# A change to a kernel

A Trainium2 kernel in raw Bass. Each change is traced through the code before it is run; then its result is given, and at the end why.

## The inputs

From the reference program:

~~~python
D_MODEL = 1024
BATCH = 1
SEQ = 256
DEPTH = 2
GRID_W = 64
CTX_LEN = 256
RET_HEADS = 4
RET_QK_HEAD = 128
RET_V_HEAD = 256
RET_QK_WIDTH = RET_HEADS * RET_QK_HEAD
RET_V_WIDTH = RET_HEADS * RET_V_HEAD
CONV_WIDTH = 1024
CONV_TAPS = 3
D_FF = 2816
CHUNK = 128
N_MOD = 9
ROPE_BASE = 10000.0
NORM_EPS = 1e-6
IN_SECTIONS = (RET_QK_WIDTH, RET_V_WIDTH, RET_QK_WIDTH, RET_V_WIDTH, CONV_WIDTH, CONV_WIDTH, CONV_WIDTH, D_MODEL, D_MODEL)
IN_WIDTH = 2 * RET_QK_WIDTH + 2 * RET_V_WIDTH + 3 * CONV_WIDTH + 2 * D_MODEL
KV_WIDTH = RET_QK_WIDTH + RET_V_WIDTH
kernel_name = "hybrid_retention_shortconv_macaron_dit"
_drawn_inputs = setup_inputs
def setup_inputs(seed: int = 0) -> dict:
    key = jax.random.key(seed)
    ks = jax.random.split(key, 20)
    def nrm(k, shape, scale=1.0):
        return jax.random.normal(k, shape, jnp.float32) * scale
    base_decay = jnp.log1p(-jnp.power(2.0, -5.0 - jnp.arange(RET_HEADS, dtype=jnp.float32)))
    return {
        "x": nrm(ks[0], (BATCH, SEQ, D_MODEL)),
        "c": nrm(ks[1], (BATCH, D_MODEL)),
        "ctx": nrm(ks[2], (BATCH, CTX_LEN, D_MODEL)),
        "c_ctx": nrm(ks[3], (D_MODEL,)),
        "norm_w": 1.0 + nrm(ks[4], (DEPTH, 3, D_MODEL), 0.05),
        "w_mod": nrm(ks[5], (DEPTH, D_MODEL, N_MOD * D_MODEL), 0.3 * D_MODEL ** -0.5),
        "b_mod": nrm(ks[6], (DEPTH, N_MOD * D_MODEL), 0.02),
        "ffn1_w_up": nrm(ks[7], (DEPTH, D_MODEL, 2 * D_FF), D_MODEL ** -0.5),
        "ffn1_w_down": nrm(ks[8], (DEPTH, D_FF, D_MODEL), D_FF ** -0.5),
        "w_in": nrm(ks[9], (DEPTH, D_MODEL, IN_WIDTH), D_MODEL ** -0.5),
        "ret_log_decay": base_decay[None, None, :] * (1.0 + nrm(ks[10], (DEPTH, 2, RET_HEADS), 0.05)),
        "conv_w": nrm(ks[11], (DEPTH, CONV_TAPS, CONV_WIDTH), CONV_TAPS ** -0.5),
        "w_ret_out": nrm(ks[12], (DEPTH, RET_V_WIDTH, D_MODEL), RET_V_WIDTH ** -0.5),
        "w_conv_out": nrm(ks[13], (DEPTH, CONV_WIDTH, D_MODEL), CONV_WIDTH ** -0.5),
        "w_out": nrm(ks[14], (DEPTH, D_MODEL, D_MODEL), D_MODEL ** -0.5),
        "ffn2_w_up": nrm(ks[15], (DEPTH, D_MODEL, 2 * D_FF), D_MODEL ** -0.5),
        "ffn2_w_down": nrm(ks[16], (DEPTH, D_FF, D_MODEL), D_FF ** -0.5),
        "final_norm_w": 1.0 + nrm(ks[17], (D_MODEL,), 0.05),
    }
def setup_inputs(seed=0):
    import zlib
    import numpy as np
    out = dict(_drawn_inputs(seed))
    spreads = {}
    factors = {'c_ctx': 3.007, 'norm_w': 2.982}
    for name, (base, spread) in spreads.items():
        noise = np.random.default_rng([zlib.crc32(name.encode()), seed]).standard_normal(out[name].shape)
        drawn = base * np.exp(spread * noise) if base else spread * noise
        out[name] = __import__('jax').numpy.asarray(drawn.astype(out[name].dtype))
    for name, factor in factors.items():
        out[name] = (out[name] * factor).astype(out[name].dtype)
    return out
~~~

## The kernel

This version passes the check below. Parts that the changes do not touch are left out, as marked.

~~~python
import math
from contextlib import ExitStack
import numpy as np
import concourse.bass as bass
from concourse import mybir
F32 = mybir.dt.float32
F32R = mybir.dt.float32r
ACT = mybir.ActivationFunctionType
ALU = mybir.AluOpType
AXX = mybir.AxisListType.X
P = 128
D = 1024
KT = D // P
NX = 256
NC = 256
DEPTH = 2
HEADS, DK, DV = 4, 128, 256
FF = 2816
JF = FF // P
# ... lines 20 to 22 left out
UW = 1024
# ... lines 24 to 30 left out
CK_ID, CK_COMB, CK_W = 0, 128, 132
# ... lines 32 to 64 left out
        self.bank, self.use = bank, use
class Stage:
    def __init__(self, kind, layer, T, which=0):
        self.kind, self.layer, self.T, self.which = kind, layer, T, which
# ... lines 69 to 76 left out
        self.stages = []
# ... lines 78 to 82 left out
    def acc(self, bank):
        self.uses[bank] += 1
        return Acc(bank, self.uses[bank])
# ... lines 86 to 101 left out
def plan():
    p = Plan()
    def stage(kind, layer, T, units, operands=0, which=0):
# ... lines 105 to 108 left out
        s.wide = kind not in ("k", "v", "down", "out") and T == NX
        if s.wide and kind in ("up", "q", "g", "conv", "gates"):
# ... lines 111 to 122 left out
    for layer in range(DEPTH):
# ... lines 124 to 160 left out
    for at, s in enumerate(p.stages):
        after = p.stages[at + 1] if at + 1 < len(p.stages) else None
# ... lines 163 to 169 left out
        elif s.kind in ("up", "k"):
# ... lines 171 to 220 left out
                s.acc.append(p.acc((5, 6, 7, 3)[c - 4] if s.wide else c % 4))
        elif s.kind in ("conv", "gates"):
            s.acc = []
# ... lines 224 to 231 stand in the diff
            if s.kind == "out":
                after.halves = [p.hn, p.hn + 1]
                p.hn += 2
        elif s.kind in ("down", "out"):
            pt = 3 if s.kind == "down" else 1
            s.split = 1 if s.kind == "down" else 2
# ... lines 238 to 253 left out
            s.half_acc = [[p.acc(7)], [p.acc(6)] * s.split]
            if s.split == 2:
                s.half_acc[0].append(p.acc(3))
# ... lines 257 to 264 left out
    for s in p.stages:
        rows = s.layer == DEPTH - 1 and s.T == NX
        for c in range(s.n):
# ... lines 268 to 270 left out
            slot = (u + (rows and s.kind in ("up", "down"))) % SLOTS
# ... lines 272 to 277 left out
            elif rows and s.kind == "down" and JF - 8 <= c < JF - 4:
# ... lines 279 to 283 left out
def build(nc, x, c, ctx_in, c_ctx, norm_w, w_mod, b_mod, up1, down1, w_in, log_decay, conv_w,
          w_ret, w_conv, w_out, up2, down2, final_w, keep_in, mix_in, out):
    pl = plan()
    stages = pl.stages
    es = ExitStack()
    cursor = [1152]
    def place(name, shape, dt=F32, at=None):
        size = 4 * int(np.prod(shape[1:]))
        if at is None:
            at = cursor[0]
            cursor[0] += (size + 31) // 32 * 32
# ... lines 295 to 300 stand in the diff
    Z = place("Z", [P, JF, 2, 512], F32R, zone)
    R = place("R", [P, KT, 2, 512], F32R, zone)
    CM = place("CM", [P, CM_W], F32, zone)
    G4 = place("G4", [P, 4, 512], F32, zone + 4 * CM_W)
# ... lines 305 to 311 left out
    ROT = place("ROT", [P, 2, HEADS, NX], F32, zone + 24576)
    KQH = place("KQH", [P, HEADS, 2, 512], F32R, zone + 32768 + 16384)
    KTT = place("KTT", [P, HEADS, 512], F32, zone + 65536)
    QTT = place("QTT", [P, HEADS, 512], F32, zone + 65536 + 8192)
# ... lines 316 to 321 left out
    XROWS = place("XROWS", [P, 4, D], F32, zone + 65536)
# ... lines 323 to 327 left out
    SQOUT = [place(f"SQOUT{t}", [P, D], F32, zone + 90112 + 4096 * t) for t in range(2)]
    S = place("S", [P, JF, 2, 512], F32, zone)
# ... lines 330 to 337 left out
    SQACC = place("SQACC", [P, 512])
    RB = place("RB", [P, 512])
    CV = place("CV", [P, 512])
    U = place("U", [P, 2, 258])
    MODACC = place("MODACC", [P, 2, UW])
# ... lines 343 to 346 left out
    CK = place("CK", [P, CK_W])
    ONES = place("ONES", [P, P])
    VT = place("VT", [P, 256])
    MODS = place("MODS", [P, DEPTH * SECTIONS, 2, KT])
# ... lines 351 to 354 left out
    LG = place("LG", [P, DEPTH * 2 * HEADS])
# ... lines 356 to 359 left out
    assert cursor[0] <= nc.sbuf_usable_end, cursor[0]
    with es:
        B = [es.enter_context(nc.psum_tensor(f"bank{i}", [P, 512], F32)) for i in range(8)]
        def sem(name):
            return es.enter_context(nc.semaphore(name))
        raw_landed = [sem(f"raw_landed{s}") for s in range(SLOTS + 5)]
        mod_landed = [sem(f"mod_landed{s}") for s in range(2)]
        drained = [sem(f"drained{b}") for b in range(8)]
        wm_landed = [sem(f"wm_landed{b}") for b in range(16)]
        c_landed, vec_landed, keep_landed, lg_landed, mixc_landed = (
            sem("c_landed"), sem("vec_landed"), sem("keep_landed"), sem("lg_landed"), sem("mixc_landed"))
# ... lines 371 to 378 stand in the diff
        hi_done, lo_done, unit_done, half_done, tail_added, high_added = (
            sem("hi_done"), sem("lo_done"), sem("unit_done"), sem("half_done"), sem("tail_added"), sem("high_added"))
        prod_done, ophi_done, oplo_done, mix_done = (
            sem("prod_done"), sem("ophi_done"), sem("oplo_done"), sem("mix_done"))
        sq_done, sqsum_done, ss_done, rb_done = (
            sem("sq_done"), sem("sqsum_done"), sem("ss_done"), sem("rb_done"))
        y_done, yhi_done, ylo_done, amul_done, gate_set = (
            sem("y_done"), sem("yhi_done"), sem("ylo_done"), sem("amul_done"), sem("gate_set"))
        rot_landed = [sem("k_swapped"), sem("q_swapped")]
        rope_part, rope_done = sem("rope_part"), sem("rope_done")
        kq_hi, kq_lo = sem("kq_hi"), sem("kq_lo")
        v_hi, v_lo, p_hi, p_lo = sem("v_hi"), sem("v_lo"), sem("p_hi"), sem("p_lo")
        exp_done, dec_part, dec_done = sem("exp_done"), sem("dec_part"), sem("dec_done")
        score_done, ov_done, osq_done, osum_done, on_done = (
            sem("score_done"), sem("ov_done"), sem("osq_done"), sem("osum_done"), sem("on_done"))
        hss_done, hrb_done = sem("hss_done"), sem("hrb_done")
        half_row_done, half_scaled, half_base_done = (
            sem("half_row_done"), sem("half_scaled"), sem("half_base_done"))
        mod_step, mod_fin, mod_spread, mods_ready = (
            sem("mod_step"), sem("mod_fin"), sem("mod_spread"), sem("mods_ready"))
        mod_summed = sem("mod_summed")
        small_set, vec_turned, x_turned = (
            sem("small_set"), sem("vec_turned"), sem("x_turned"))
        c_turned, sc_wide, wm_used, cols_done, mods0_done = (
            sem("c_turned"), sem("sc_wide"), sem("wm_used"), sem("cols_done"), sem("mods0_done"))
        x_summed, ctx_summed, x_rooted, x_inverse, diag_done, rb0_done = (
            sem("x_summed"), sem("ctx_summed"), sem("x_rooted"), sem("x_inverse"), sem("diag_done"), sem("rb0_done"))
        xn_done, full_done, y0_hi, y0_lo, scale_set = (
            sem("xn_done"), sem("full_done"), sem("y0_hi"), sem("y0_lo"), sem("scale_set"))
        pair_hi_done, pair_lo_done, y0_right = sem("pair_hi_done"), sem("pair_lo_done"), sem("y0_right")
        left_units, first_copied, first_gate, first_prod, keys_copied = (
            sem("left_units"), sem("first_copied"), sem("first_gate"), sem("first_prod"), sem("keys_copied"))
        pair_landed = [[sem(f"pair_landed{i}{g}") for g in range(4)] for i in range(2)]
        pair_next = [sem(f"pair_next{i}") for i in range(2)]
        left_done, right_done, out_stored = sem("left_done"), sem("right_done"), sem("out_stored")
# ... lines 414 to 416 left out
        def spare(tensor, j, n):
            return tensor[:, j:j + n, :, HALF:2 * HALF]
        def strip(slot, raw=False):
            home = (S if raw else Z) if slot < SLOTS + 4 else (XN if raw else Y)
            return home, (slot - SLOTS) % 4
        def weights(u, part):
# ... lines 423 to 426 left out
            return spare(home, 4 * e + 2 * part, 2)
# ... lines 428 to 437 left out
        def gate_row(r, c):
            return H[:, 4 * r + 2 * c:4 * r + 2 * c + 2, HALF:2 * HALF]
        def raw_weights(u):
            slot = pl.slot[u]
            if slot < SLOTS:
                return RAW[slot][:, 0:unit_words(u)]
# ... lines 444 to 450 stand in the diff
        TCOLS = (slice(0, P), slice(P, 2 * P))
        HCOLS = (slice(0, HALF), slice(HALF, 2 * HALF))
        def drain_wait(eng, acc):
            eng.wait_ge(drained[acc.bank], acc.use)
        def bank_wait(eng, acc):
            if acc.use > 1:
                eng.wait_ge(drained[acc.bank], acc.use - 1)
# ... lines 458 to 460 left out
        def v_half(half, tt):
            return V[:, tt, 512 * half:512 * half + 512].rearrange("p (a n) -> p a n", a=2)
        def unit_words(u):
            for s in stages:
                if s.u <= u < s.u + s.n:
                    short = s.kind == "down" and not s.rows and (u - s.u) % 3 == 2
# ... lines 467 to 470 left out
        def follows(s):
            return stages[stages.index(s) + 1]
# ... lines 473 to 475 left out
        def _(sp):
            def load(u, src):
                slot = pl.slot[u]
                if u in pl.spreads:
                    sp.wait_ge(mod_fin, 8 * (pl.spreads[u] - 1))
# ... lines 481 to 484 left out
                if pl.prior[u] is not None:
                    sp.wait_ge(unit_done, pl.prior[u] + 1)
                dst = raw_weights(u)
                if slot < SLOTS:
                    dst = dst.rearrange("p (k n) -> p k n", k=src.shape[1])
                else:
                    dst = dst.rearrange("p c a n -> p (c a) n")
# ... lines 492 to 497 left out
                sp.dma_start(dst, src).then_inc(raw_landed[slot], 16)
# ... lines 499 to 501 left out
            for t, src in enumerate((x[0], ctx_in[0])):
                sp.dma_start(XROWS[:, 2 * t:2 * t + 2, :], src.rearrange("(t p) d -> p t d", p=P)
                             ).then_inc(x_landed[t], 16)
                if t == 0:
                    sp.dma_start(CK[:], keep_in).then_inc(keep_landed, 16)
            for s in stages:
                if s.kind == "ada":
# ... lines 509 to 514 left out
                    def load_pair(i, ks):
                        v = wu.rearrange("(k p) n -> p k n", p=P)
                        sp.dma_start(RAWP[i][:, ks, :], v[:, ks, i * FF:i * FF + 2 * P]).then_inc((pair_next[i] if ks.start == 1 else pair_landed[i][ks.start // 2]), 16)
# ... lines 518 to 534 left out
                elif s.kind == "down":
# ... lines 536 to 539 left out
                elif s.kind in ("k", "q", "g", "out", "conv", "gates"):
                    wl = w_in[s.layer]
                    parts = {"k": [(wl, COL_K)], "q": [(wl, COL_Q)], "g": [(wl, COL_G)],
                             "conv": [(wl, COL_CC), (wl, COL_CX), (wl, COL_CB)],
                             "gates": [(wl, COL_GR), (wl, COL_GC), (w_ret[s.layer], 0), (w_conv[s.layer], 0)],
                             "out": [(w_out[s.layer], 0)]}[s.kind]
                    if s.kind == "conv":
                        r = stages[stages.index(s) - 2]
                        sp.wait_ge(ov_done, r.ov + r.nO * HEADS)
                    for cc in range(s.n):
                        if s.wide and s.kind == "conv" and cc == 12:
                            sp.wait_ge(gates_set, 2)
                            sp.wait_ge(ov_done, pl.ov)
                            for i in range(2):
                                sp.dma_start(MODACC[0:1, i, :], MR[:, KT * i:KT * i + KT]).then_inc(gate_rows, 16)
                            sp.dma_start(final_row, final_w.partition_broadcast(P).rearrange("p (j n) -> p j n", n=HALF)
                                         ).then_inc(final_landed, 16)
                        if s.wide and s.kind == "gates" and cc < 7:
                            sp.wait_ge(gate_rows, 32 + 16 * cc)
                            n = 2 ** cc
# ... lines 560 to 570 stand in the diff
                        sp.dma_start(out[0, t * P:(t + 1) * P, 0:512], TMP[:, 2 * t, :]).then_inc(out_stored, 16)
                    sp.wait_ge(out_stored, 64)
        @block.tensor
        def _(pe):
            mm = nc.tensor.matmul
            def block_mm(bank, u, kk, X, k, cols, first, end):
                hi, lo = wblock(u, 0, kk), wblock(u, 1, kk)
                mm(bank, hi, X[:, k, 0, cols], start=first, stop=False)
                mm(bank, hi, X[:, k, 1, cols], start=False, stop=False)
                return mm(bank, lo, X[:, k, 0, cols], start=False, stop=end)
            def wide_unit(u, bank, X, cols, operands):
                pe.wait_ge(hi_done, u + 1)
                for k in range(KT):
                    if operands is not None:
                        pe.wait_ge(oplo_done, operands + k + 1)
                    mm(halves2(bank[:]), wblock(u, 0, k), X[:, k, :, cols], start=(k == 0), stop=False)
# ... lines 587 to 590 left out
            def unit(s, cc, acc, X, k0=0, nk=KT, first=True, end=True, operands=None):
                u = s.u + cc
                if first:
                    bank_wait(pe, acc)
# ... lines 595 to 625 left out
            def first_four(s, after_out, between):
                for cc in range(3):
                    bank_wait(pe, s.acc[cc])
                pe.wait_ge(lo_done, s.u + 3)
                for h, cols in enumerate(HCOLS):
                    if h == 1:
                        for cc in range(3):
                            bank_wait(pe, s.second[cc])
# ... lines 634 to 637 left out
                    if h == 0:
                        bank_wait(pe, s.acc[3])
# ... lines 640 to 646 left out
            def last_half(s, tail, X, h, cols):
                acc = s.half_acc[h][0]
                bank_wait(pe, acc)
# ... lines 650 to 714 left out
            def turn_rows(out_s, t):
                for c, (src, ready) in enumerate(((SQACC, xn_left), (RB, xn_right))):
                    a = out_s.acc[2 * t + c]
                    pe.wait_ge(ready, t + 1)
                    drain_wait(pe, a)
                    for m in range(4):
                        ins = nc.tensor.transpose(B[a.bank][:, m * P:(m + 1) * P], src[:, m * P:(m + 1) * P], ident)
                    ins.then_inc(xn_turned, 1)
            def row_units(s, t, between=None):
# ... lines 724 to 727 left out
                for k in range(KT):
# ... lines 729 to 731 left out
                    for cc in range(4):
# ... lines 733 to 735 left out
                        first = k == 0 and (t == 0 or not joined)
# ... lines 737 to 755 left out
            ident = CK[:, CK_ID:CK_ID + P]
# ... lines 757 to 759 left out
            for s in stages:
# ... lines 761 to 860 left out
                elif s.kind in ("up", "k"):
                    before = stages[stages.index(s) - 1]
# ... lines 863 to 874 left out
                elif s.kind == "v":
                    for cc in range(8):
                        half, kp = cc // 4, cc % 4
                        u = s.u + cc
                        pe.wait_ge(lo_done, u + 1)
                        for kk in range(2):
                            k = 2 * kp + kk
                            for tt in range(4):
                                if k == 0:
                                    bank_wait(pe, s.acc[4 * half + tt])
# ... lines 885 to 889 left out
                elif s.kind == "ret":
# ... lines 891 to 898 left out
                    def scores(h):
                        for half in range(2):
                            acc = s.sc[h, half]
                            bank_wait(pe, acc)
# ... lines 903 to 906 left out
                        if not small:
                            bank_wait(pe, s.sc[h, 2])
# ... lines 909 to 912 left out
                    def outputs(h):
# ... lines 914 to 917 left out
                        for e in range(s.nO):
                            pe.wait_ge(p_lo, s.score + s.nP * h + 2 + e)
                            bank_wait(pe, s.pv[h, e])
# ... lines 921 to 930 left out
                    def head_sumsq(h):
                        pe.wait_ge(osum_done, s.hh + h + 1)
                        bank_wait(pe, s.hs[h])
                        mm(B[s.hs[h].bank][:, 0:T], ONES[:], TMP[:, 2 * (h % 2), 0:T], start=True, stop=True
                           ).then_inc(hss_done, 1)
                    g = follows(s)
# ... lines 937 to 958 left out
                elif s.kind in ("g", "conv"):
                    for cc in range(s.early if s.kind == "g" else 0, s.n):
                        unit(s, cc, s.acc[cc], Y)
                elif s.kind == "gates":
# ... lines 963 to 976 stand in the diff
                    else:
                        row_stage(s, Z, s.o - s.n)
                elif s.kind in ("down", "out"):
                    X, pt = (Z, 3) if s.kind == "down" else (M, 1)
                    nx = follows(s)
                    for n in range(KT - s.split):
                        for part in range(pt):
                            nk = min(KT, JF - KT * part)
                            ready = s.o - (JF if s.kind == "down" else KT) if n == 0 else None
                            unit(s, n * pt + part, s.acc[n], X, KT * part, nk, part == 0, part == pt - 1, ready)
                    tail = range(s.u + (KT - s.split) * pt, s.u + s.n)
                    if s.kind == "down":
# ... lines 989 to 991 left out
                    for h, cols in enumerate(HCOLS):
                        for i, u in enumerate(tail):
                            part, to = i % pt, i // pt
                            if part == 0 and (h == 0 or to == 0):
                                bank_wait(pe, s.half_acc[h][to])
                            bank = B[s.half_acc[h][to].bank][:, HCOLS[h * to]]
# ... lines 998 to 1010 left out
        def _(act):
            A = nc.scalar.activation
            split_at = [0]
            def split_upto(u):
                while split_at[0] <= min(u, last_u - 1):
# ... lines 1016 to 1018 left out
                    A(weights(v, 0), raw_weights(v), ACT.Copy).then_inc(hi_done, 1)
# ... lines 1020 to 1030 left out
            def square(s, n, h, acc):
# ... lines 1032 to 1036 left out
                if n == 0:
                    if follows(s).halves[0]:
                        act.wait_ge(ss_done, follows(s).halves[0])
                    dst = SQACC[:, cols]
                elif n == KT - 1:
                    dst = CV[:, cols]
                else:
                    if n > 2:
                        act.wait_ge(sqsum_done, s.add[n - 2, None])
                    dst = TMP[:, n % 2, cols]
                A(dst, H[:, n, cols], ACT.Square).then_inc(sq_done, 1)
            def root(s, h):
                cols, acc = HCOLS[h], s.ss_acc[h]
                act.wait_ge(ss_done, s.halves[h] + 1)
                A(RB[:, cols], B[4][:, 0:HALF], ACT.Sqrt, bias=EPST[:, 0:1], scale=1.0 / D).then_inc(drained[acc.bank], 1)
# ... lines 1052 to 1058 left out
            def upper_half(s, cc, dst):
                act.wait_ge(unit_done, s.u + cc + 1)
                A(dst, B[s.acc[cc].bank][:, HALF:2 * HALF], ACT.Copy).then_inc(half_copied, 1)
            def first_upper(s, cc, dst):
                act.wait_ge(left_units, 3 * s.border + cc + 1)
                A(dst[:, HCOLS[0]], B[s.acc[cc].bank][:, HALF:2 * HALF], ACT.Copy).then_inc(first_copied, 1)
                act.wait_ge(unit_done, s.u + cc + 1)
                A(dst[:, HCOLS[1]], B[s.second[cc].bank][:, HALF:2 * HALF], ACT.Copy).then_inc(first_copied, 1)
            def operand_hi(s, o, X, acc=None, product=None):
# ... lines 1068 to 1071 left out
                A(X[:, o - s.o, 0, s.cols], TMP[:, 2 + o % 2, s.cols], ACT.Copy).then_inc(ophi_done, 1)
            def row_square(r, t, c):
                n = 4 * r + 2 * t + c
                act.wait_ge(xrow_done, n + 1)
                if n:
                    act.wait_ge(xsq_done, n)
# ... lines 1078 to 1129 left out
            for s in stages:
# ... lines 1131 to 1286 left out
                elif s.kind == "k" or s.kind == "q":
# ... lines 1288 to 1290 left out
                    dst = KTT if s.kind == "k" else QTT
# ... lines 1292 to 1307 left out
                elif s.kind == "v":
# ... lines 1309 to 1311 left out
                    for cc in range(8):
# ... lines 1313 to 1327 left out
                        if cc % 4 == 3:
                            act.wait_ge(unit_done, s.u + cc + 1)
                            for tt in range(4):
                                b = s.acc[4 * (cc // 4) + tt].bank
                                A(VR[s.layer][cc // 4][:, :, tt, :], B[b][:].rearrange("p (a n) -> p a n", a=2), ACT.Copy
                                  ).then_inc(drained[b], 1)
                        if cc == 4:
                            value_hi(s, 0)
                elif s.kind == "ret":
                    def head_out(h):
                        for e in range(s.nO):
                            act.wait_ge(ov_done, s.ov + s.nO * h + e + 1)
                            A(O[:, 2 * h:2 * h + 2, e * NX:(e + 1) * NX],
                              B[s.pv[h, e].bank][:].rearrange("p (a b) -> p a b", a=2), ACT.Copy
                              ).then_inc(drained[s.pv[h, e].bank], 1)
# ... lines 1343 to 1348 left out
                    def head_root(h):
# ... lines 1350 to 1353 left out
                        A(RB[:, cols], B[b][:, cols], ACT.Sqrt, bias=EPST[:, 0:1], scale=1.0 / DV
                          ).then_inc(drained[b], 1)
                    def probs_hi(h):
                        for t in range(s.nP):
                            drain_wait(act, s.sc[h, t])
                            A(prob(1, h, t), prob(0, h, t), ACT.Copy).then_inc(p_hi, 1)
# ... lines 1360 to 1381 left out
                elif s.kind == "g":
                    for cc in range(s.n):
# ... lines 1384 to 1400 left out
                        else:
                            A(TMP[:, o % 2, cols], B[s.acc[cc].bank][:, cols], ACT.Silu
                              ).then_inc(drained[s.acc[cc].bank], 1)
# ... lines 1404 to 1406 left out
                elif s.kind == "conv":
                    for cc in range(s.n):
# ... lines 1409 to 1418 left out
                        elif role == 0:
# ... lines 1420 to 1422 left out
                            A(TMP[:, n % 2, cols], B[s.acc[cc].bank][:, cols], ACT.Copy
                              ).then_inc(drained[s.acc[cc].bank], 1)
# ... lines 1425 to 1428 left out
                    else:
                        operand_hi(s, s.o + KT - 1, C, s.acc[s.n - 1])
                elif s.kind == "gates":
# ... lines 1432 to 1442 stand in the diff
                            elif n:
                                act.wait_ge(mix_done, s.mix + 2 * (n - 1) + role - 1)
                            upper_half(s, cc, TMP[:, role, HALF:2 * HALF])
# ... lines 1446 to 1452 left out
                        elif role == 0:
# ... lines 1454 to 1456 left out
                            A(TMP[:, n % 2, cols], B[s.acc[cc].bank][:, cols], ACT.Sigmoid
                              ).then_inc(drained[s.acc[cc].bank], 1)
# ... lines 1459 to 1465 left out
                        elif role == 1:
# ... lines 1467 to 1469 left out
                            A(CV[:, cols], B[s.acc[cc].bank][:, cols], ACT.Sigmoid
                              ).then_inc(drained[s.acc[cc].bank], 1)
# ... lines 1472 to 1477 left out
        def _(dve):
# ... lines 1479 to 1586 left out
            def residual(s, n, acc, h=None, to=0):
                for cond in range(s.segs) if h is None else (h,):
                    cols = HCOLS[cond]
                    src = cols if h is None else HCOLS[to]
                    ins = V_.scalar_tensor_tensor(H[:, n, cols], B[acc.bank][:, src], GATE[:, cond, n:n + 1],
                                                  H[:, n, cols], ALU.mult, ALU.add)
                return ins
            def tail_residual(s, n, h):
# ... lines 1595 to 1599 left out
                acc = s.half_acc[h][to]
                if s.kind == "down":
# ... lines 1602 to 1604 left out
                    residual(s, n, acc, h, 1).then_inc(drained[acc.bank], 1)
                    return
                ins = residual(s, n, acc, h, h * to)
                if h == 0 or n == KT - 1:
# ... lines 1609 to 1614 stand in the diff
                V_.tensor_copy(gate_row(r, c).rearrange("p a (b q) -> p a b q", b=2), rows[:, c, :, :, :]).then_inc(dense, 1)
            def row_residual(s, r, t, c):
                i = 2 * t + c
                acc, part = s.acc[i], PARTS[:, c, :, HALF:2 * HALF]
                if i < 3:
                    dve.wait_ge(row_done, 3 * r + i + 1)
                else:
                    dve.wait_ge(unit_done, s.u + s.n)
                V_.tensor_tensor(part, halves2(B[acc.bank][:]), gate_row(r, c), ALU.mult).then_inc(drained[acc.bank], 1)
                drain_wait(dve, acc)
                V_.tensor_tensor(xrow(t, c), part, xrow(t, c), ALU.add).then_inc(xrow_done, 1)
            def last_residual(s, e):
                part, x = PARTS[:, 1, :, HALF:2 * HALF], xrow(1, 1)
                if e == 0:
                    dve.wait_ge(half_row_done, 1)
                    V_.tensor_tensor(part, halves2(B[s.acc[3].bank][:]), gate_row(1, 1), ALU.mult).then_inc(half_scaled, 1)
                    dve.wait_ge(half_scaled, 1)
                    V_.tensor_tensor(x, part, x, ALU.add).then_inc(xrow_done, 1)
                else:
                    dve.wait_ge(xrow_done, 8)
# ... lines 1635 to 1638 left out
                    V_.tensor_tensor(x[:, 1, :], part[:, 1, :], x[:, 1, :], ALU.add).then_inc(xrow_done, 1)
# ... lines 1640 to 1642 left out
            def xn_rows(t):
# ... lines 1644 to 1646 left out
                V_.tensor_scalar(halves2(SQACC[:]), xrow(t, 0), RT4[:, t:t + 1], None, ALU.mult).then_inc(xn_left, 1)
# ... lines 1648 to 1665 left out
            def merge_first(s, cc, dst):
                for h, acc in enumerate((s.acc[cc], s.second[cc])):
                    dve.wait_ge(first_copied, 6 * s.border + 2 * cc + h + 1)
                    V_.tensor_tensor(dst[:, HCOLS[h]], B[acc.bank][:, 0:HALF], dst[:, HCOLS[h]], ALU.add
                                     ).then_inc(drained[acc.bank], 1)
            def merge(s, cc, src, dst=None):
                dve.wait_ge(half_copied, s.hc + cc + 1)
                acc = s.acc[cc]
                V_.tensor_tensor(src if dst is None else dst, B[acc.bank][:, 0:HALF], src, ALU.add
                                 ).then_inc(drained[acc.bank], 1)
            def value_lo(s, half):
                for tt in range(4):
                    dve.wait_ge(v_hi, 8 * s.layer + 4 * half + tt + 1)
                    V_.tensor_tensor(VL[s.layer][half][:, :, tt, :], VR[s.layer][half][:, :, tt, :],
                                     v_half(half, tt).bitcast(F32), ALU.subtract).then_inc(v_lo, 1)
# ... lines 1681 to 1692 left out
            for s in stages:
                T, cols = s.T, s.cols
                if s.kind == "ada":
                    def mods0(g):
# ... lines 1697 to 1706 left out
                        ins.then_inc(drained[acc.bank], 1)
# ... lines 1708 to 1747 left out
                    def xn(*ks):
                        for k in ks:
                            drain_wait(dve, s.turn[k])
                            V_.tensor_tensor(XN[:, k, 1, :], H[:, k, :], RB[:], ALU.mult).then_inc(xn_done, 1)
# ... lines 1752 to 1755 left out
                    def h_copy(*ks):
                        for k in ks:
                            dve.wait_ge(x_turned, k + 1)
                            V_.tensor_copy(H[:, k, :], B[s.turn[k].bank][:]).then_inc(drained[s.turn[k].bank], 1)
# ... lines 1760 to 1767 left out
                    V_.tensor_copy(VT[:, 0:248], B[6][:, 0:248]).then_inc(drained[6], 1)
                    h_copy(4)
                    dve.wait_ge(rb0_done, 1)
                    V_.tensor_copy(RB[:], B[s.rb_acc.bank][:]).then_inc(drained[s.rb_acc.bank], 1)
# ... lines 1772 to 1797 left out
                elif s.kind == "up":
                    if s.joint:
                        split_upto(s.u + 4)
                    for cc in range(s.n):
# ... lines 1802 to 1822 left out
                        elif cc % 2 == 1:
# ... lines 1824 to 1830 left out
                            V_.tensor_tensor(TMP[:, 2 + o % 2, cols], B[s.acc[cc].bank][:, cols], TMP[:, o % 2, cols],
                                             ALU.mult).then_inc(drained[s.acc[cc].bank], 1)
                        mod_work(u)
                    operand_lo(s, s.o + JF - 1, Z)
# ... lines 1835 to 1840 stand in the diff
                    row_residual(s, 0, 0, 0)
                    row_residual(s, 0, 0, 1)
                    row_inverse(0, 0)
                    xn_rows(0)
# ... lines 1845 to 1866 left out
                elif s.rows:
# ... lines 1868 to 1871 left out
                    for t in range(2):
                        for c in range(2 - t):
                            row_residual(s, 1, t, c)
                            dve.wait_ge(xrow_done, 4 + 2 * t + c + 1)
                            V_.tensor_tensor(halves2(TMP[:, 2 * t + c, :]), xrow(t, c), final_row[:, 2 * c:2 * c + 2, :],
                                             ALU.mult).then_inc(scaled, 1)
                        if t == 1:
                            last_residual(s, 0)
                            last_residual(s, 1)
                            dve.wait_ge(xrow_done, 9)
                            V_.tensor_tensor(halves2(TMP[:, 3, :]), xrow(1, 1), final_row[:, 2:4, :], ALU.mult
# ... lines 1883 to 1886 left out
                                         ).then_inc(right_done, 1)
                elif s.kind in ("down", "out"):
                    pt = 3 if s.kind == "down" else 1
# ... lines 1890 to 1895 stand in the diff
                                mod_work(s.u + n * pt + part)
                        dve.wait_ge(unit_done, s.u + (n + 1) * pt)
                        residual(s, n, s.acc[n]).then_inc(drained[s.acc[n].bank], 1)
# ... lines 1899 to 1921 left out
                elif s.kind == "k" or s.kind == "q":
                    if s.joint:
                        split_upto(s.u + 4)
                    for cc in range(4):
                        step(s.u + cc)
                        if s.joint and cc < 3:
                            merge_first(s, cc, TMP[:, cc, :])
# ... lines 1929 to 1934 stand in the diff
                    cos, sin = heads2(CM[:, CM_COS:CM_COS + NX]), heads2(CM[:, CM_SIN:CM_SIN + NX])
                    at = stages.index(s)
                    dve.wait_ge(mixc_landed, 16 * (s.layer + 1))
                    for cc in range(8):
                        step(s.u + cc)
                        if cc < 4:
                            g = cc
                            src = (KTT if g < 2 else QTT)[:, 2 * (g % 2):2 * (g % 2) + 2, 0:NX]
# ... lines 1943 to 1950 left out
                            for e in stages[at - 2 if g < 2 else at - 1].acc:
                                drain_wait(dve, e)
                            if g == 0 and stages[at - 1].wide:
                                for e in stages[at - 1].acc:
# ... lines 1955 to 1981 left out
                elif s.kind == "ret":
                    nP, nO = s.nP, s.nO
                    dve.wait_ge(dec_done, 2 * HEADS * (s.layer + 1))
                    def probs(h):
                        if h >= 2:
                            dve.wait_ge(ov_done, s.ov + nO * (h - 1))
                        for t in range(nP):
                            dve.wait_ge(score_done, s.score + nP * h + t + 1)
                            bank = s.sc[h, t].bank
                            dst = prob(0, h, t)
                            d = DEC[:, h, 2 * t:2 * t + 2, :] if t < 2 else DEC[:, h, 0:2, :]
                            V_.tensor_tensor(dst, B[bank][:].rearrange("p (a n) -> p a n", a=2), d, ALU.mult
                                             ).then_inc(drained[bank], 1)
# ... lines 1995 to 2060 left out
                elif s.kind == "conv":
                    dve.wait_ge(small_set, 3)
                    for cc in range(s.n):
                        n, role = cc // 3, cc % 3
                        u, o, mx = s.u + cc, s.o + n, s.mix + 3 * n
                        step(u)
                        bank = s.acc[cc].bank
                        if role == 0 and s.wide:
                            merge(s, cc, TMP[:, 0, HALF:2 * HALF])
                        if role == 1:
                            if s.wide:
                                merge(s, cc, TMP[:, 1, HALF:2 * HALF])
                                drain_wait(dve, s.acc[cc])
                            else:
                                dve.wait_ge(unit_done, u + 1)
                            drain_wait(dve, s.acc[cc - 1])
                            if mx:
                                dve.wait_ge(mix_done, mx)
                            if s.wide:
                                V_.tensor_tensor(U[:, 0, 1:NX + 1], TMP[:, 0, HALF:2 * HALF], TMP[:, 1, HALF:2 * HALF],
                                                 ALU.mult).then_inc(taken, 1)
                                dve.wait_ge(taken, n + 1)
                            else:
                                a, b = (v.rearrange("p (s n) -> p s n", s=s.segs)
                                        for v in (TMP[:, n % 2, cols], B[bank][:, cols]))
                                V_.tensor_tensor(U[:, 0:s.segs, 1:NX + 1], b, a, ALU.mult).then_inc(drained[bank], 1)
# ... lines 2087 to 2093 left out
                            for tap in range(3):
                                src = U[:, 0:s.segs, tap:tap + NX]
# ... lines 2096 to 2103 left out
                        if role == 2:
# ... lines 2105 to 2112 left out
                            else:
                                dve.wait_ge(unit_done, u + 1)
                                dve.wait_ge(mix_done, mx + 3)
                                V_.tensor_tensor(TMP[:, 2 + o % 2, cols], B[bank][:, cols], CV[:, cols], ALU.mult
                                                 ).then_inc(drained[bank], 1)
                        mod_work(u)
                    operand_lo(s, s.o + KT - 1, C)
                elif s.kind == "gates":
                    for cc in range(s.n):
# ... lines 2122 to 2145 left out
                        if role == 2:
# ... lines 2147 to 2150 left out
                            V_.tensor_tensor(TMP[:, 2 + o % 2, cols], B[bank][:, cols], TMP[:, n % 2, cols], ALU.mult
                                             ).then_inc(drained[bank], 1)
                        if role == 3:
                            dve.wait_ge(unit_done, u + 1)
                            drain_wait(dve, s.acc[cc - 2])
                            V_.tensor_tensor(CV[:, cols], B[bank][:, cols], CV[:, cols], ALU.mult
                                             ).then_inc(drained[bank], 1)
# ... lines 2158 to 2180 left out
~~~

## The check

Each version is built for the chip and then run in the instruction-level simulator with its race detector on. The run must end, and the outputs must be finite and agree with the reference within bounds. A version can fail by a data race, a semaphore race, a deadlock, NaN or inf, wrong values, a read of memory that it has not written, or a refusal by the build. The simulator fills memory that was never written with NaN and refuses most reads of bytes that still belong to an earlier tile.

## Change 1, to the kernel above

~~~diff
--- before.py
+++ after.py
@@ -224,8 +224,6 @@
             for c in range(s.n):
                 s.acc.append(p.acc(c % (8 if s.wide and s.kind == "conv" else 4)))
         elif s.rows:
-            if s.kind == "out":
-                s.ht = [p.acc(4 + i) for i in range(4)]
             s.acc = [p.acc(4 + i) for i in range(4)]
             if s.kind == "down":
                 s.rest_acc = p.acc(0)
@@ -295,6 +293,8 @@
         return nc.alloc_sbuf_tensor_at(name, shape, dt, offset=at)
     H = place("H", [P, KT, 512])
     XN = place("XN", [P, KT, 2, 512], F32, cursor[0])
+    XROW = place("XROW", [P, 2, D], F32, cursor[0] - 16384)
+    TURNED = place("TURNED", [P, KT, NX], F32, cursor[0] - 8192)
     Y = place("Y", [P, KT, 2, 512], F32R)
     zone = cursor[0]
     cursor[0] += 98304
@@ -371,8 +371,8 @@
         x_landed = [sem("x_landed"), sem("ctx_landed")]
         gate_done, half_copied, taken = sem("gate_done"), sem("half_copied"), sem("taken")
         gates_set, gate_rows, final_landed = sem("gates_set"), sem("gate_rows"), sem("final_landed")
-        ht_turned, row_done, xrow_done, xsq_done, ssb_done = (
-            sem("ht_turned"), sem("row_done"), sem("xrow_done"), sem("xsq_done"), sem("ssb_done"))
+        blocks_turned, rows_landed, row_done, xrow_done, xsq_done, ssb_done = (
+            sem("blocks_turned"), sem("rows_landed"), sem("row_done"), sem("xrow_done"), sem("xsq_done"), sem("ssb_done"))
         xroot_done, xinv_done, xn_left, xn_right, xn_turned, scaled, dense = (
             sem("xroot_done"), sem("xinv_done"), sem("xn_left"), sem("xn_right"), sem("xn_turned"), sem("scaled"),
             sem("dense"))
@@ -444,7 +444,12 @@
             home, e = strip(slot, raw=True)
             return spare(home, 4 * e + 2, 2)
         def xrow(t, c):
-            return spare(S, 16 + 2 * t + c, 1).rearrange("p j a n -> p (j a) n")
+            return halves2(XROW[:, t, 512 * c:512 * c + 512])
+        def row_move(sp, i):
+            t, b, q = i // 16, i // 4 % 4, i % 4
+            dst = XROW[32 * b:32 * b + 32, t, :].rearrange("p (k n) -> p k n", n=P)[:, :, 32 * q:32 * q + 32]
+            sp.dma_start(dst, TURNED[32 * q:32 * q + 32, :, (4 * t + b) * 32:(4 * t + b) * 32 + 32]
+                         ).then_inc(rows_landed, 16)
         def halves2(ap):
             return ap.rearrange("p (a n) -> p a n", a=2)
         final_row = spare(S, 20, 2).rearrange("p j a n -> p (j a) n")
@@ -560,11 +565,18 @@
                             sp.dma_start(MODACC[n:2 * n, :, :], MODACC[0:n, :, :]).then_inc(gate_rows, 16)
                         w, base = parts[cc % len(parts)]
                         load(s.u + cc, block_of(w, 0, KT, base + (cc // len(parts)) * P))
+                        if s.wide and s.kind == "g" and cc < 4:
+                            for i in range(16 + 4 * cc, 20 + 4 * cc):
+                                row_move(sp, i)
                 elif s.kind == "v":
                     v = w_in[s.layer].rearrange("(k p) n -> p k n", p=P)
                     for cc in range(8):
                         half, kp = cc // 4, cc % 4
                         load(s.u + cc, v[:, 2 * kp:2 * kp + 2, COL_V + 512 * half:COL_V + 512 * half + 512])
+                        if s.layer == DEPTH - 1 and half:
+                            sp.wait_ge(blocks_turned, KT)
+                            for i in range(4 * kp, 4 * kp + 4):
+                                row_move(sp, i)
                 elif s.kind == "final":
                     for t in range(2):
                         sp.wait_ge(left_done, t + 1)
@@ -963,14 +975,6 @@
                     for cc in range(s.n):
                         ready = {2: s.o - 2 * KT, 3: s.o - KT}.get(cc)
                         unit(s, cc, s.acc[cc], (Y, Y, R, C)[cc % 4], operands=ready)
-                        if s.wide and cc in (8, 12, 16, 20):
-                            i = cc // 4 - 2
-                            a = follows(s).ht[i]
-                            bank_wait(pe, a)
-                            for m in range(4):
-                                ins = nc.tensor.transpose(B[a.bank][:, m * P:(m + 1) * P],
-                                                          H[:, 4 * (i % 2) + m, TCOLS[i // 2]], ident)
-                            ins.then_inc(ht_turned, 1)
                 elif s.rows:
                     if s.kind == "out":
                         row_stage(s, M, s.o - s.n, lambda: turn_rows(s, 0))
@@ -1432,11 +1436,6 @@
                     for cc in range(s.n):
                         n, role = cc // 4, cc % 4
                         step(s.u + cc)
-                        if s.wide and cc in (9, 13, 17, 21):
-                            i = cc // 4 - 2
-                            act.wait_ge(ht_turned, i + 1)
-                            a = follows(s).ht[i]
-                            A(xrow(i // 2, i % 2), halves2(B[a.bank][:]), ACT.Copy).then_inc(drained[a.bank], 1)
                         if s.wide:
                             if n and role < 2:
                                 act.wait_ge(gate_done, s.gt + 2 * (n - 1) + role + 1)
@@ -1609,6 +1608,8 @@
                     ins.then_inc(drained[acc.bank], 1)
                 else:
                     ins.then_inc(tail_added, 1)
+            def turn_block(n):
+                V_.transpose(TURNED[:, n, :], H[:, n, 0:NX]).then_inc(blocks_turned, 1)
             def gate_row_dense(r, c):
                 dve.wait_ge(gate_rows, 32 + 16 * 7)
                 rows = MODACC[:, r, :].rearrange("p (q c a b) -> p c a b q", c=2, a=2, b=2)
@@ -1835,6 +1836,7 @@
                 elif s.rows and s.kind == "out":
                     nx = follows(s)
                     norm_scale(nx)
+                    dve.wait_ge(rows_landed, 16 * 32)
                     dve.wait_ge(amul_done, 2 * norm_count[0])
                     dve.wait_ge(dense, 2)
                     split_upto(nx.u + 3)
@@ -1890,6 +1892,9 @@
                     nx = follows(s)
                     set_gate(s)
                     for n in range(KT - s.split):
+                        if n and s.kind == "down" and s.layer == DEPTH - 1:
+                            drain_wait(dve, s.acc[n - 1])
+                            turn_block(n - 1)
                         for part in range(pt):
                             step(s.u + n * pt + part)
                             if part < pt - 1:
@@ -1929,6 +1934,12 @@
                         if s.wide:
                             merge(s, cc, TMP[:, cc, HALF:2 * HALF], QTT[:, cc, cols])
                         mod_work(s.u + cc)
+                    if s.kind == "k" and s.layer == DEPTH - 1:
+                        before = stages[stages.index(s) - 1]
+                        drain_wait(dve, before.acc[KT - 2])
+                        turn_block(KT - 2)
+                        drain_wait(dve, before.half_acc[0][0])
+                        turn_block(KT - 1)
                 elif s.kind == "v":
                     def heads2(ap):
                         return ap.rearrange("p (a n) -> p a n", a=1).broadcast_to([P, 2, NX])
~~~

### Trace

1. Hunks, in order.
- Plan: the four `s.ht` accumulators on banks 4 to 7 go, and later use counts on those banks fall by one each.
- Placement: `XROW` [P, 2, 1024] at `cursor[0] - 16384`, `TURNED` [P, 8, 256] at `cursor[0] - 8192`.
- Semaphores: `ht_turned` out, `blocks_turned` and `rows_landed` in.
- `xrow(t, c)` now views `XROW`; `row_move` is a DMA of [32, 8, 32] from `TURNED` to `XROW`.
- SP: 16 moves in `v` of the last layer, 16 in the wide `g`.
- PE and ACT: transposes of `H` and their copies out of PSUM removed.
- DVE: `turn_block(n)`, a transpose from `H[:, n, 0:NX]` to `TURNED[:, n, :]`; calls in `down` and `k` of the last layer; a wait for `rows_landed` 512 in the row `out` stage.

2. Removed waits. The block held `bank_wait`, `act.wait_ge(ht_turned, i + 1)`, and one drain increment per bank. Plan use and drain disappear together, so counts such as `drained[acc.bank]` against `acc.use` stay matched. `ident` still exists for `turn_rows`. This removal leaves nothing waiting on a missing increment.

3. Index arithmetic of the new path. VectorE transposes only 32×32 blocks, as the Trainium skill's VectorE page says, so `TURNED[32q+i, k, 32j+p]` holds `H[32q+p, k, 32j+i]`: feature 128k+32q+p, token 32j+i. With j = 4t+b, `row_move` puts it at `XROW[32b+i, t, 128k+32q+p]`, which is token 128t+32b+i. First move i=0: t=0, b=0, q=0. Middle i=17: t=1, b=0, q=1. Last i=31: t=1, b=3, q=3, source columns 224 to 255. Both sides are [32, 8, 32], with partitions in dim 0. The mapping is right.

4. Counts. `v` with `half` = 1 issues 4·kp to 4·kp+3, so 0 to 15; `g` with cc 0 to 3 issues 16 to 31. That is 32 moves of 16, or 512, and the wait asks for `16 * 32`. It is the full sum, so sharing one semaphore does no harm. `blocks_turned` reaches 8: n=1..6 in `down` turn blocks 0 to 5, and `k` turns 6 and 7. `range(KT - s.split)` with split 1 is 0..6, which fits.

5. Where do the new tensors lie? `cursor` starts at 1152. `H` is 8·512·4 = 16384 bytes with no `at`, so it occupies 1152 to 17536 and the cursor becomes 17536. `XN` is given an `at`, so the cursor does not move. `XROW` is therefore at 17536 − 16384 = 1152, the first byte of `H`, and covers 8192 bytes: `H[:, 0:4, :]`. `TURNED` is at 9344 and covers `H[:, 4:8, :]`. `Y` is placed only afterwards. Overlap is not refused at placement in this code: `XN` lies on `Y` and `R` on `Z` already. The question is whether those parts of `H` are dead.

6. `H[:, k, :]` is 2048 bytes and `TURNED[:, n, :]` is 1024, so `TURNED[:, n, :]` is `H[:, 4 + n // 2, 256 * (n % 2):...]`.
- n=1 in the `down` loop: `turn_block(0)` writes `H[:, 4, 0:256]`. Tile 4 has not had its residual; `residual(s, 4, ...)` later reads `H[:, n, cols]` as the addend. The live x values are gone.
- n=2: `turn_block(1)` writes `H[:, 4, 256:512]`, the context half, also live for this joint stage.
- n=5: `turn_block(4)` writes `H[:, 6, 0:256]`, before residual 6.
- n=6: `turn_block(5)` writes `H[:, 6, 256:512]`; the same iteration's residual reads it.
The wait before each block is `drain_wait(dve, s.acc[n - 1])`, which protects the source and says nothing of the destination. So wrong values are certain if the run gets to comparison.

7. Are there also unordered accesses? In `k`, `turn_block(KT - 2)` writes `TURNED[:, 6, :]`, which is `H[:, 7, 0:256]`. Next, `drain_wait(dve, before.half_acc[0][0])`, already satisfied by the earlier `down` stage, and then `turn_block(KT - 1)` reads `H[:, 7, 0:256]`. Those are exactly the bytes just written, with no wait on `blocks_turned` between. The Trainium skill's VectorE page warns that the per-op drain does not make a same-engine read-after-write safe without a semaphore. This is a read-after-write that nothing orders.

8. A second pair crosses engines. `gate_row(r, c)` is `H[:, 4r+2c:4r+2c+2, HALF:2*HALF]`, so `gate_row(0, c)` lies in `XROW[:, 0:2, :]` and `gate_row(1, c)` in `TURNED`. `gate_row_dense` copies into it on DVE after `dve.wait_ge(gate_rows, 32 + 16 * 7)`. Those increments come from DMAs that SP issues after the moves. The only wait on `rows_landed` is in the row `out` stage, two waits before `dve.wait_ge(dense, 2)`. The calls of `gate_row_dense` are left out, but two must stand earlier on the DVE queue for that wait to end; `norm_scale` is left out too, so their exact place is not proven. The copy and the move in any case share bytes that both need.

9. Other places. `sp.wait_ge(blocks_turned, KT)` precedes the first move, so every `TURNED` byte is written before being read; no unwritten memory arises. Views are in bounds. Transpose operands are fp32 in SBUF, in 32-divisible shapes. `blocks_turned` depends on DVE finishing the `k` loop, and SP has loaded the `k` units and five `v` units by then; no cycle shows.

10. Weighing. The root is the placement of both tensors on `H` while `H` still holds the residual. It corrupts values on every schedule, but the comparison comes only at the end. Before that, the run meets the adjacent, unwaited write and read of `H[:, 7, 0:256]` in `k`. With the race detector on, the forecast is a data race, with finite wrong values as the alternative if the detector lets same-engine pairs through.

Verdict before the run: it fails with a data race (chance of passing: 3 in 100).

### Result

The version read memory that it had not written, or went out of bounds.

~~~text
RuntimeError: Attempt to read data for sbuf tensor H_49 (id: 6) accessed memory that's potentially conflicting with
  - TURNED_52 (line 293, 
~~~

## Trying a fix

Steps 5 and 6 found it: the message reads `H_49` (id 6) where `TURNED_52` conflicts, and line 293 belongs to `TURNED_52`; the text is cut there. A repair must delay turning until `k` has consumed `Y`, then keep blocks, rows and gate rows apart.

~~~diff
--- before.py
+++ after.py
@@ -294,6 +294,4 @@
     H = place("H", [P, KT, 512])
     XN = place("XN", [P, KT, 2, 512], F32, cursor[0])
-    XROW = place("XROW", [P, 2, D], F32, cursor[0] - 16384)
-    TURNED = place("TURNED", [P, KT, NX], F32, cursor[0] - 8192)
     Y = place("Y", [P, KT, 2, 512], F32R)
     zone = cursor[0]
@@ -445,10 +443,12 @@
             return spare(home, 4 * e + 2, 2)
         def xrow(t, c):
-            return halves2(XROW[:, t, 512 * c:512 * c + 512])
+            return H[:, 4 * t + 2 * c:4 * t + 2 * c + 2, 0:HALF]
         def row_move(sp, i):
             t, b, q = i // 16, i // 4 % 4, i % 4
-            dst = XROW[32 * b:32 * b + 32, t, :].rearrange("p (k n) -> p k n", n=P)[:, :, 32 * q:32 * q + 32]
-            sp.dma_start(dst, TURNED[32 * q:32 * q + 32, :, (4 * t + b) * 32:(4 * t + b) * 32 + 32]
-                         ).then_inc(rows_landed, 16)
+            at = HALF + 32 * (4 * t + b)
+            src = H[32 * q:32 * q + 32, :, at:at + 32].rearrange("p (j e) n -> p j e n", e=2)
+            for e in range(2):
+                dst = H[32 * b:32 * b + 32, 4 * t:4 * t + 4, P * e + 32 * q:P * e + 32 * q + 32]
+                sp.dma_start(dst, src[:, :, e, :]).then_inc(rows_landed, 16)
         def halves2(ap):
             return ap.rearrange("p (a n) -> p a n", a=2)
@@ -1610,6 +1610,7 @@
                     ins.then_inc(tail_added, 1)
             def turn_block(n):
-                V_.transpose(TURNED[:, n, :], H[:, n, 0:NX]).then_inc(blocks_turned, 1)
+                V_.transpose(H[:, n, HALF:2 * HALF], H[:, n, 0:NX]).then_inc(blocks_turned, 1)
             def gate_row_dense(r, c):
+                dve.wait_ge(rows_landed, 16 * 64)
                 dve.wait_ge(gate_rows, 32 + 16 * 7)
                 rows = MODACC[:, r, :].rearrange("p (q c a b) -> p c a b q", c=2, a=2, b=2)
@@ -1837,5 +1838,5 @@
                     nx = follows(s)
                     norm_scale(nx)
-                    dve.wait_ge(rows_landed, 16 * 32)
+                    dve.wait_ge(rows_landed, 16 * 64)
                     dve.wait_ge(amul_done, 2 * norm_count[0])
                     dve.wait_ge(dense, 2)
@@ -1893,7 +1894,4 @@
                     set_gate(s)
                     for n in range(KT - s.split):
-                        if n and s.kind == "down" and s.layer == DEPTH - 1:
-                            drain_wait(dve, s.acc[n - 1])
-                            turn_block(n - 1)
                         for part in range(pt):
                             step(s.u + n * pt + part)
@@ -1937,6 +1935,7 @@
                     if s.kind == "k" and s.layer == DEPTH - 1:
                         before = stages[stages.index(s) - 1]
-                        drain_wait(dve, before.acc[KT - 2])
-                        turn_block(KT - 2)
+                        for n in range(KT - 1):
+                            drain_wait(dve, before.acc[n])
+                            turn_block(n)
                         drain_wait(dve, before.half_acc[0][0])
                         turn_block(KT - 1)
~~~

Blocks now go to the context half of `H`, dead once `k` has used `Y`; rows return to the left half after all eight transposes, and `gate_row_dense` waits for every move. Each move becomes two three-dimensional DMAs, so 64 increments of 16 give 1024. The remaining risks are left-out readers of `H`, the transitive ordering of the context reads before the transposes, and a refused access pattern. No space is added, so passing is more likely than not. Chance of passing: 72 in 100.

The patched version passed the check.

The run confirms the cure in the simulator; the patched version was not run on a chip. Line 293 of the changed file is the `return nc.alloc_sbuf_tensor_at(...)` line in `place`, which every placed tensor shares; it is the name `TURNED_52` that singles out the tensor. The patch gives up turning blocks during `down`. "A repair must delay turning" is too strong: free bytes for `TURNED` would also do. "dead once `k` has used `Y`" rests on left-out lines. The wait in `gate_row_dense` and the loop's extra drain waits were not tested alone. No other printed place needs the same mend.

## Why change 1 failed

The rule is the check's: most reads of bytes that still belong to another tile are refused. At n=4 in the last layer's `down`, `residual(s, 4, ...)` is likely the refused read.

Before the change the transposes wrote PSUM, and `xrow` lay in `spare(S, ...)`, so none of these lines wrote into `H`.

A chip would compute wrong values (not run): the code alone shows transposed tile 0 replacing x values that the residual still needs.

The trace in hindsight. Steps 5 and 6 reach the cause, and their arithmetic recounts correctly. Step 6 stops short: "wrong values are certain if the run gets to comparison" holds as a condition, but the step does not ask whether a read of `H` over `TURNED` bytes may proceed, although the check says that most such reads are refused. Step 9's "no unwritten memory arises" asked only about reads of `TURNED`, never about reads of `H` under its own name.

Step 10 then ranks the pair in `k` first. The `down` loop comes earlier: tile 4 is overwritten at n=1 and n=2 and read at n=4, before `k` starts. So the forecast of a data race in step 10 and in the verdict was wrong.

Step 7's unwaited pair of `turn_block(KT - 2)` and `turn_block(KT - 1)` is real by the VectorE page, but no run reached it. In the patched version each transpose reads columns 0 to 255 of its own tile and writes 256 to 511, so the pair shares no bytes. Step 8's clash was not reached either. The turned blocks and `gate_row` still share bytes there, and the wait for `rows_landed` in `gate_row_dense` orders the gate copy after every move.

To carry over. When a change places a tensor at a computed offset over another, work out the byte range and find any read under one name of bytes last written under the other. Most such reads are refused in this simulator before any values are compared.
